# Moving the low-part split of the index queries from the Vector engine to GpSimd, with its own semaphore and a combined wait helper

A Trainium2 kernel in raw Bass, reviewed for correctness before it was run.

## The reference

~~~python
import jax, jax.numpy as jnp
from jax import lax
import numpy as np
D_MODEL = 1024
BATCH = 1
SEQ = 1024
DEPTH = 2
DEC_BATCH = 1
DEC_SEQ = 64
PAST_LEN = 256
CHUNK = 64
MIX_W = D_MODEL
W_A = MIX_W // 2
W_B = MIX_W - W_A
HD_A = 64
N_HEADS_A = W_A // HD_A
N_KV_A = 2
N_IDX = 4
IDX_DIM = 64
MAX_TOPK = 256
HD_B = 128
N_HEADS_B = W_B // HD_B
Q_BLOCK = 128
ROPE_THETA = 10000.0
EPS = 1e-6
IDX_SCALE = (IDX_DIM ** -0.5) * (N_IDX ** -0.5)
IN_SIZES = (W_A, N_KV_A * HD_A, N_KV_A * HD_A, W_A,
            N_IDX * IDX_DIM, IDX_DIM, N_IDX,
            W_B, W_B, W_B, W_B)
IN_W = sum(IN_SIZES)
kernel_name = 'hymba_dsa_retention_stream_step'
def split_cols(p):
    out = []
    o = 0
    for n in IN_SIZES:
        out.append(p[..., o:o + n])
        o += n
    return out
def rms_norm(x, g):
    xf = x.astype(jnp.float32)
    y = xf * lax.rsqrt(jnp.mean(xf * xf, axis=-1, keepdims=True) + EPS)
    return (y * g.astype(jnp.float32)).astype(x.dtype)
def rope(x, pos):
    d = x.shape[-1]
    half = d // 2
    inv = ROPE_THETA ** (-jnp.arange(half, dtype=jnp.float32) * 2.0 / d)
    ang = pos.astype(jnp.float32)[:, None] * inv[None, :]
    cos = jnp.cos(ang)[None, :, None, :]
    sin = jnp.sin(ang)[None, :, None, :]
    xf = x.astype(jnp.float32)
    x1, x2 = xf[..., :half], xf[..., half:]
    return jnp.concatenate([x1 * cos - x2 * sin, x2 * cos + x1 * sin], axis=-1).astype(x.dtype)
def chunk_limit(pos):
    return (pos // CHUNK + 1) * CHUNK
def dsa_attention(q, qi, wi, pos, k, v, ki):
    B, T = q.shape[0], q.shape[1]
    S = k.shape[1]
    topk = min(MAX_TOPK, S // 4)
    qb = min(Q_BLOCK, T)
    nb = T // qb
    key_pos = jnp.arange(S, dtype=jnp.int32)
    def blocks(a):
        return jnp.moveaxis(a.reshape((B, nb, qb) + a.shape[2:]), 1, 0)
    def one_block(args):
        q_b, qi_b, wi_b, pos_b = args
        lim = chunk_limit(pos_b)
        rel = jax.nn.relu(jnp.einsum('bqhd,bsd->bqhs', qi_b, ki).astype(jnp.float32))
        score = jnp.einsum('bqhs,bqh->bqs', rel, wi_b.astype(jnp.float32)) * IDX_SCALE
        score = jnp.where(key_pos[None, None, :] < lim[None, :, None], score, -jnp.inf)
        _, idx = lax.top_k(score, topk)
        valid = idx < lim[None, :, None]
        kg = jax.vmap(lambda a, i: a[i])(k, idx)
        vg = jax.vmap(lambda a, i: a[i])(v, idx)
        qg = q_b.reshape(B, qb, N_KV_A, N_HEADS_A // N_KV_A, HD_A)
        logits = jnp.einsum('bqngd,bqknd->bqngk', qg, kg).astype(jnp.float32) * (HD_A ** -0.5)
        logits = jnp.where(valid[:, :, None, None, :], logits, -jnp.inf)
        p = jax.nn.softmax(logits, axis=-1).astype(v.dtype)
        o = jnp.einsum('bqngk,bqknd->bqngd', p, vg)
        return o.reshape(B, qb, N_HEADS_A * HD_A)
    out = lax.map(one_block, (blocks(q), blocks(qi), blocks(wi), pos.reshape(nb, qb)))
    return jnp.moveaxis(out, 0, 1).reshape(B, T, N_HEADS_A * HD_A)
def retention(q, k, v, s0):
    B, T, H, d = q.shape
    c = min(CHUNK, T)
    nc = T // c
    lg = jnp.log1p(-jnp.exp2(-5.0 - jnp.arange(H, dtype=jnp.float32)))
    i = jnp.arange(c, dtype=jnp.float32)
    diff = i[:, None] - i[None, :]
    dmask = jnp.exp(jnp.where(diff >= 0, diff[None] * lg[:, None, None], -jnp.inf))
    q_dec = jnp.exp((i + 1.0)[:, None] * lg[None, :])
    k_dec = jnp.exp((c - 1.0 - i)[:, None] * lg[None, :])
    s_dec = jnp.exp(c * lg)
    def step(s, blk):
        qc, kc, vc = blk
        att = jnp.einsum('bihd,bjhd->bhij', qc, kc) * dmask[None]
        o = (jnp.einsum('bhij,bjhe->bihe', att, vc)
             + jnp.einsum('bihd,bhde->bihe', qc, s) * q_dec[None, :, :, None])
        s = s * s_dec[None, :, None, None] + jnp.einsum('bjhd,bjhe->bhde', kc * k_dec[None, :, :, None], vc)
        return s, o
    def blocks(a):
        return jnp.moveaxis(a.astype(jnp.float32).reshape(B, nc, c, H, d), 1, 0)
    s, o = lax.scan(step, s0.astype(jnp.float32), (blocks(q), blocks(k), blocks(v)))
    return jnp.moveaxis(o, 0, 1).reshape(B, T, H, d), s
def head_group_norm(o):
    mu = jnp.mean(o, axis=-1, keepdims=True)
    var = jnp.mean(jnp.square(o - mu), axis=-1, keepdims=True)
    return (o - mu) * lax.rsqrt(var + EPS)
def trunk_layer(x, c, pos, w_ada, b_ada, g_pre, w_in, w_out, g_post, past):
    B, T, _ = x.shape
    mod = jax.nn.silu(c) @ w_ada + b_ada
    shift, scale, gate = jnp.split(mod, 3, axis=-1)
    h = rms_norm(x, g_pre) * (1.0 + scale[:, None, :]) + shift[:, None, :]
    q_a, k_a, v_a, gate_a, q_i, k_i, w_i, q_b, k_b, v_b, gate_b = split_cols(h @ w_in)
    q_a = rope(q_a.reshape(B, T, N_HEADS_A, HD_A), pos)
    k_a = rope(k_a.reshape(B, T, N_KV_A, HD_A), pos)
    v_a = v_a.reshape(B, T, N_KV_A, HD_A)
    q_i = rope(q_i.reshape(B, T, N_IDX, IDX_DIM), pos)
    k_i = rope(k_i.reshape(B, T, 1, IDX_DIM), pos)[:, :, 0]
    if past is None:
        k_all, v_all, ki_all = k_a, v_a, k_i
        s0 = jnp.zeros((B, N_HEADS_B, HD_B, HD_B), jnp.float32)
    else:
        k_all = jnp.concatenate([past[0], k_a], axis=1)
        v_all = jnp.concatenate([past[1], v_a], axis=1)
        ki_all = jnp.concatenate([past[2], k_i], axis=1)
        s0 = past[3]
    o_a = dsa_attention(q_a, q_i, w_i, pos, k_all, v_all, ki_all)
    q_b = rope(q_b.reshape(B, T, N_HEADS_B, HD_B), pos)
    k_b = rope(k_b.reshape(B, T, N_HEADS_B, HD_B), pos) * (HD_B ** -0.5)
    v_b = v_b.reshape(B, T, N_HEADS_B, HD_B)
    o_b, s_new = retention(q_b, k_b, v_b, s0)
    o_b = head_group_norm(o_b).reshape(B, T, W_B).astype(x.dtype)
    mixed = jnp.concatenate([o_a * jax.nn.silu(gate_a), o_b * jax.nn.silu(gate_b)], axis=-1)
    y = rms_norm(mixed @ w_out, g_post)
    x = x + gate[:, None, :] * y
    return x, (k_a, v_a, k_i, s_new.astype(x.dtype))
def setup_inputs(seed: int = 0) -> dict:
    key = jax.random.key(seed)
    ks = jax.random.split(key, 16)
    f32 = jnp.float32
    D = D_MODEL
    return {
        'x_prompt': jax.random.normal(ks[0], (BATCH, SEQ, D), f32),
        'x_sample': jax.random.normal(ks[1], (DEC_BATCH, DEC_SEQ, D), f32),
        'cache_k_a': jax.random.normal(ks[2], (DEPTH, DEC_BATCH, PAST_LEN, N_KV_A, HD_A), f32),
        'cache_v_a': jax.random.normal(ks[3], (DEPTH, DEC_BATCH, PAST_LEN, N_KV_A, HD_A), f32),
        'cache_kidx_a': jax.random.normal(ks[4], (DEPTH, DEC_BATCH, PAST_LEN, IDX_DIM), f32),
        'state_s_b': 0.5 * jax.random.normal(ks[5], (DEPTH, DEC_BATCH, N_HEADS_B, HD_B, HD_B), f32),
        'c_prompt': jax.random.normal(ks[6], (BATCH, D), f32),
        'c_sample': jax.random.normal(ks[7], (DEC_BATCH, D), f32),
        'w_ada': 0.5 * (D ** -0.5) * jax.random.normal(ks[8], (DEPTH, D, 3 * D), f32),
        'b_ada': 0.02 * jax.random.normal(ks[9], (DEPTH, 3 * D), f32),
        'g_pre': 1.0 + 0.05 * jax.random.normal(ks[10], (DEPTH, D), f32),
        'w_in': (D ** -0.5) * jax.random.normal(ks[11], (DEPTH, D, IN_W), f32),
        'w_out': (MIX_W ** -0.5) * jax.random.normal(ks[12], (DEPTH, MIX_W, D), f32),
        'g_post': 1.0 + 0.05 * jax.random.normal(ks[13], (DEPTH, D), f32),
    }
def reference(x_prompt, x_sample, cache_k_a, cache_v_a, cache_kidx_a, state_s_b,
              c_prompt, c_sample, w_ada, b_ada, g_pre, w_in, w_out, g_post):
    past_len = cache_k_a.shape[2]
    pos_p = jnp.arange(x_prompt.shape[1], dtype=jnp.int32)
    pos_s = past_len + jnp.arange(x_sample.shape[1], dtype=jnp.int32)
    hp, hs = x_prompt, x_sample
    kp, vp, kip, sp = [], [], [], []
    ksm, vsm, kism, ssm = [], [], [], []
    for l in range(DEPTH):
        hp, (k_n, v_n, ki_n, s_n) = trunk_layer(hp, c_prompt, pos_p, w_ada[l], b_ada[l], g_pre[l],
                                                w_in[l], w_out[l], g_post[l], None)
        kp.append(k_n); vp.append(v_n); kip.append(ki_n); sp.append(s_n)
        hs, (k_n, v_n, ki_n, s_n) = trunk_layer(hs, c_sample, pos_s, w_ada[l], b_ada[l], g_pre[l],
                                                w_in[l], w_out[l], g_post[l],
                                                (cache_k_a[l], cache_v_a[l], cache_kidx_a[l], state_s_b[l]))
        ksm.append(k_n); vsm.append(v_n); kism.append(ki_n); ssm.append(s_n)
    return (hp, hs,
            jnp.stack(kp), jnp.stack(vp), jnp.stack(kip), jnp.stack(sp),
            jnp.stack(ksm), jnp.stack(vsm), jnp.stack(kism), jnp.stack(ssm))
_drawn_inputs = setup_inputs
def setup_inputs(seed=0):
    import zlib
    import numpy as np
    out = dict(_drawn_inputs(seed))
    spreads = {}
    factors = {}
    for name, (base, spread) in spreads.items():
        noise = np.random.default_rng([zlib.crc32(name.encode()), seed]).standard_normal(out[name].shape)
        drawn = base * np.exp(spread * noise) if base else spread * noise
        out[name] = __import__('jax').numpy.asarray(drawn.astype(out[name].dtype))
    for name, factor in factors.items():
        out[name] = (out[name] * factor).astype(out[name].dtype)
    return out
~~~

## The kernel before

This version passed the check below.

Parts that the change does not touch are left out, as marked.

~~~python
from contextlib import ExitStack
import numpy as np
import concourse.bass as bass
from concourse import mybir
ALU = mybir.AluOpType
ACT = mybir.ActivationFunctionType
F32 = mybir.dt.float32
F32R = mybir.dt.float32r
BF16 = mybir.dt.bfloat16
I32 = mybir.dt.int32
P = 128
D = 1024
KT = D // P
DEPTH = 2
SEQ = 1024
DEC = 64
PAST = 256
PT_ = SEQ // P
NT = PT_ + 1
SAMPLE = PT_
CHUNK = 64
HD = 64
TURN_QUARTER = 2
QUARTERS = 4
NKV = 2
GROUP = 4
NHB = 4
TOPK = 256
TOPK_S = min(TOPK, (PAST + DEC) // 4)
EPS = 1e-6
ATT_SCALE = HD ** -0.5
IDX_SCALE = 64 ** -0.5 * 4 ** -0.5
BIG = 2.0 ** 100
LOWEST = -3e38
HUGE = 3.4e38
Q_A, K_A, V_A, G_A, Q_I, Q_B, G_END = 0, 512, 640, 768, 1280, 1604, 3652
KIND = ["idx"] + ["ret"] * NHB + ["gate"] + ["att"] * NKV + ["out"] * 2
WIDTH = [324] + [512] * 5 + [384] * 2 + [512] * 2
NCH = len(KIND)
STEPS = DEPTH * NCH * NT
RET0, GATE, ATT0, OUT0, OUT1 = 1, 5, 6, 8, 9
SAMPLE_KEYS = SEQ
KEY_BLOCKS = PT_ + PAST // P + 1
SAMPLE_BLOCK = KEY_BLOCKS - 1
NKEYS = KEY_BLOCKS * P
SEARCHED = list(range(2, NT))
NS = len(SEARCHED)
ON_ACT = [PT_ - 2, PT_ - 1]
ON_DVE = [t for t in SEARCHED if t not in ON_ACT]
COLUMN = {t: n for n, t in enumerate(ON_DVE + ON_ACT)}
ND, NA = len(ON_DVE), len(ON_ACT)
BITS = 32
COUNTS = BITS * ND
# ... lines 54 to 66 left out
ROPE = ordinals(("idx", "ret", "att"))
RET = ordinals(("ret",))
ATT = ordinals(("att",))
GATES = ordinals(("gate",))
HILO = ordinals(("idx", "att"))
ROPE_STEPS = sorted(ROPE)
RET_STEPS = sorted(RET)
HILO_STEPS = sorted(HILO)
ATT_STEPS = sorted(ATT)
# ... lines 76 to 86 left out
SCORE_COLS = score_offset(NT)
assert SCORE_COLS == NT * 512
XLAG = 2
RAW_TILES = [SAMPLE - 2, SAMPLE - 1, SAMPLE]
# ... lines 91 to 141 left out
EXP_SLOT, TURN_SLOT, VALUE_SLOT, COPY_SLOT, BACK_SLOT = 1, 3, 7, 8, 9
# ... lines 143 to 160 left out
FIRST_GROUPS = (0, 2, 1, 3)
ADA_FIRST = [(0, grp, k) for grp in FIRST_GROUPS for k in range(KT)]
ADA_GROUPS = [(0, 4), (0, 5)] + [(l, grp) for l in range(1, DEPTH) for grp in range(6)]
ADA_LATER = [(l, grp, k) for l, grp in ADA_GROUPS for k in range(KT)]
ADA_QUOTA = {**{t: 4 for t in range(3, NT)},
# ... lines 166 to 173 left out
EARLY_GROUPS = [ada_group(t) for t in range(NT) if ada_group(t) is not None]
# ... lines 175 to 190 left out
RAW = raw_items()
RAW_AT = {item: n for n, item in enumerate(RAW)}
# ... lines 193 to 220 left out
TURNS, LOGITS = plan_units()
TURN_AT = {key: n for n, key in enumerate(TURNS)}
IDX_TURN_AT = {("q", g): n for n, g in enumerate(k for k in range(STEPS) if kind(k) == "idx")}
ATT_LOGITS = [key for key in LOGITS if key[0] == "l" and kind(key[1]) == "att"]
LOGITS = [key for key in LOGITS if key not in set(ATT_LOGITS)]
LOGIT_AT = {key: n for n, key in enumerate(LOGITS)}
ATT_LOGIT_AT = {key: n for n, key in enumerate(ATT_LOGITS)}
PART_AT = {part: n for n, part in enumerate((g, p) for g in ATT_STEPS for p in range(len(att_parts(g))))}
RB = 2
RAWS = 3
RELUS = 4
ADA_SLOTS = 5
WS = 2 * KT - 2
LATE = 2 * KT - WS
ADAS = 8
QUOTAS = (4.75, 4.75)
# ... lines 237 to 261 left out
class Ring:
# ... lines 263 to 266 left out
    def bank(self, key):
        return self.banks[self.place(key)[0]]
    def wait_free(self, eng, key):
        slot, turn = self.place(key)
        if turn:
            eng.wait_ge(self.taken[slot], turn)
    def wait_full(self, eng, key):
        slot, turn = self.place(key)
        eng.wait_ge(self.full[slot], turn + 1)
    def wait_taken(self, eng, key):
        slot, turn = self.place(key)
        eng.wait_ge(self.taken[slot], turn + 1)
    def filled(self, ins, key):
        ins.then_inc(self.full[self.place(key)[0]], 1)
    def take(self, ins, key):
        ins.then_inc(self.taken[self.place(key)[0]], 1)
class Stores:
    def __init__(self, sem):
        self.sem, self.issued = sem, 0
    def add(self, dma):
        dma.then_inc(self.sem, 16)
        self.issued += 16
    def wait(self, eng):
        if self.issued:
            eng.wait_ge(self.sem, self.issued)
def build(nc, x_prompt, x_sample, cache_k_a, cache_v_a, cache_kidx_a, state_s_b, c_prompt, c_sample,
          w_ada, b_ada, g_pre, w_in, w_out, g_post,
# ... lines 294 to 296 left out
    with ExitStack() as ctx:
        def sb(name, shape, dt=F32):
            return ctx.enter_context(nc.sbuf_tensor(name, shape, dt))
        def sem(name):
            return ctx.enter_context(nc.semaphore(name))
        mixed_dram = nc.dram_tensor("mixed_dram", (NT, P, D), F32, kind="Internal").ap()
        gates_dram = nc.dram_tensor("gates_dram", (NT, P, 512), F32, kind="Internal").ap()
        x_dram = nc.dram_tensor("x_dram", (NT, P, D), F32, kind="Internal").ap()
# ... lines 305 to 315 left out
        U = sb("U", [P, 6016])
# ... lines 317 to 400 left out
        def bank(name):
            return ctx.enter_context(nc.psum_tensor(name, [P, 512], F32))
# ... lines 403 to 434 left out
        h_lo_ready = sem("h_lo_ready")
        mix_hi_ready = sem("mix_hi_ready")
        proj_done = sem("proj_done")
        proj_taken = sem("proj_taken")
        low_copied = sem("low_copied")
        sample_summed = sem("sample_summed")
        rope_done = sem("rope_done")
        index_weights_ready = sem("index_weights_ready")
        turn_full = [sem(f"turn_full{n}") for n in range(RB)]
        turn_taken = [sem(f"turn_taken{n}") for n in range(RB)]
        queries_high = sem("queries_high")
        queries_split = sem("queries_split")
        keys_high = sem("keys_high")
        keys_split = sem("keys_split")
        cache_high = sem("cache_high")
        cache_split = sem("cache_split")
        first_quarter = sem("first_quarter")
        idx_turned = sem("idx_turned")
        idx_turn_taken = sem("idx_turn_taken")
        logit_full = [sem(f"logit_full{n}") for n in range(RB)]
        logit_taken = [sem(f"logit_taken{n}") for n in range(RB)]
        att_full = [sem(f"att_full{n}") for n in range(3)]
        att_taken = [sem(f"att_taken{n}") for n in range(3)]
        relu_used = sem("relu_used")
        neg_ready = sem("neg_ready")
# ... lines 460 to 487 left out
        logits = Ring(logit_banks, LOGIT_AT, logit_full, logit_taken)
        att_logits = Ring([*logit_banks, spare], ATT_LOGIT_AT, att_full, att_taken)
        def turns_of(g):
            return idx_turns if kind(g) == "idx" else turns
        def ada_row(n):
            return ada_row_idx if n in EARLY_GROUPS else ada_row_ret
        def ring_of(g):
            return att_logits if kind(g) == "att" else logits
        def cache_ordinal(g):
            return sum(1 for k in range(g + 1) if has_cache_turn(k))
        def splits_before(g):
            return sum(1 for k in HILO if k < g)
        def hidden_half(l, t, u):
            return 2 * (l * NT + t) + u
        def tokens(t):
            return P if t < SAMPLE else DEC
        def x_slot(n):
            return n % 3
        def x_before(n):
            return [m for m in range(n) if x_slot(m) == x_slot(n)]
        def xt(n):
            return third_input if n < NT and x_slot(n) == 2 else xt_slots[x_slot(n)]
        def turned_raw(l, t):
            return l == 0 or t in RAW_TILES
        def diagonal_ordinal(l, t):
            return t if l == 0 else NT + (l - 1) * len(RAW_TILES) + RAW_TILES.index(t)
        def diagonal(l, t):
            return (late_diagonal if l else root_diagonal)[:, t % 2, :]
        def wait_x(eng, n):
            eng.wait_ge(x_landed[x_slot(n)], 16 * (len(x_before(n)) + 1))
        def xn(l, t):
            return xn_slots[t % xns(l)]
# ... lines 520 to 529 left out
        def out_ordinal(g):
            l = lct(g)[0]
            return 1 + (RET[g] + l * NKV * NT if g in RET else (l + 1) * NHB * NT + ATT[g])
        def keys_stored_before(g):
            return 16 * sum(1 for k in HILO if k < g and ROPE[k] % 2 == ROPE[g] % 2)
        def x_ordinal(l, t):
            return (l + 1) * NT + t
        def wait_keys_free(eng, g):
            n = HILO[g]
            last_use = n - n % NT - 2 if n % NT < SAMPLE else n - NT
            for m in {n - 2, last_use}:
                if m >= 0:
                    j = HILO_STEPS[m]
                    t = lct(j)[2]
                    if kind(j) == "att" or t in SEARCHED:
                        held = valid_keys(t) if kind(j) == "idx" else blocks_of(t)[1] * P
                        ring_of(j).wait_full(eng, ("l", j, 3, len(key_parts(held)) - 1))
        def wait_cache_free(eng, g):
            if HILO[g] >= NT:
                j = HILO_STEPS[HILO[g] - NT + 1]
                n = valid_keys(SAMPLE) if kind(j) == "idx" else blocks_of(SAMPLE)[1] * P
                ring_of(j).wait_full(eng, ("l", j, 3, len(key_parts(n)) - 1))
        def raw_value(n):
            return 16 * sum(2 if RAW[m][0] == "w" and KIND[RAW[m][1] // KT % NCH] == "att" else 1
# ... lines 554 to 556 left out
        def _(sp):
# ... lines 558 to 624 left out
            for i in range(-1, STEPS + 2):
# ... lines 626 to 694 left out
                if kind(i - 1) == "att":
# ... lines 696 to 702 left out
                    else:
                        sp.wait_ge(masks_done, l * NS + SEARCHED.index(6) + 1)
                    a = 256 * (c - ATT0)
                    sp.dma_start(gate_in[:, n % 2, :], gates_dram[t, :, a:a + 256]).then_inc(gate_landed[n % 2], 16)
# ... lines 707 to 744 left out
        def _(pe):
# ... lines 746 to 759 left out
            def project(g, quarter):
                C = g // NT
# ... lines 762 to 785 left out
            def dot_keys(i, q):
# ... lines 787 to 800 left out
                for h, p in heads:
                    a, m = parts[p]
                    key = ("l", g, h, p)
                    out, both_halves = ring.bank(key)[:, 0:m], queries[:, HILO[g] % 2, h, :]
                    nc.tensor.matmul(out, both_halves, keys_hi[:, k0 + a:k0 + a + m], start=True, stop=False)
                    ring.filled(nc.tensor.matmul(out, both_halves, keys_lo[:, k0 + a:k0 + a + m],
# ... lines 807 to 814 left out
            def weigh_values(g):
# ... lines 816 to 820 left out
                for p, (a, m) in enumerate(att_parts(g)):
# ... lines 822 to 824 left out
                    for b in range(m // P):
                        kb = a // P + b
                        v = values[:, c - ATT0, first + kb, :]
                        for pair in (0, 1):
                            ins = nc.tensor.matmul(out_bank[HD * pair:HD * pair + HD, 0:256], v,
                                                   probsT[part + pair][:, :, b * P:(b + 1) * P],
                                                   start=(kb == 0), stop=(kb == nblk - 1))
                    ins.then_inc(pv_done, 1)
            def turn_back(g):
                pe.wait_ge(out_taken, out_ordinal(g) + 1)
                turn(("o", g), [out_T[:, b * P:(b + 1) * P] for b in (0, 1)])
            def middle(g, q):
                t = lct(g)[2]
                if q == 0 and (kind(g) == "idx" and t in SEARCHED or kind(g) == "att"):
                    pe.wait_ge(queries_split, HILO[g] + 1)
                    pe.wait_ge(keys_split, HILO[g] + 1)
                    if t == SAMPLE:
                        pe.wait_ge(cache_split, cache_ordinal(g))
                values_first = q == QUARTERS - 1
                if att_head(g + 1, q, TURN_SLOT) is not None and not values_first:
                    turn_probs(att_head(g + 1, q, TURN_SLOT), False)
                if dots_at(g + 1, q):
                    dot_keys(g + 1, q)
                if kind(g) == "ret" and q == 1:
                    turns.wait_taken(pe, ("q", g))
                    qk = qkT[:, RET[g] % 3, :]
                    logits.wait_free(pe, ("att", g))
# ... lines 852 to 967 left out
        def _(act):
# ... lines 969 to 986 left out
            squared = []
            def square(src, total, signal, value, dump):
                if squared:
                    act.wait_ge(*squared[-1])
                nc.scalar.activation(dump, src, ACT.Square, scale=D ** -0.5, accum_out=total).then_inc(signal, 1)
                squared.append((signal, value))
            def split_weights(s):
                n = RAW_AT[("w", s)]
                C = s // KT
# ... lines 996 to 1009 left out
            def take_projection(g):
                l, c, t = lct(g)
                act.wait_ge(proj_done, g + 1)
                src = proj[g % 2]
                if kind(g - 1) == "idx" and kind(g) == "ret":
                    act.wait_ge(proj_taken, g)
                if t == SAMPLE:
                    w = WIDTH[c]
                    if g // NT:
                        act.wait_ge(sample_summed, g // NT)
                    act.wait_ge(rope_done, sum(1 for k in ROPE if k < g))
                    if splits_before(g):
                        act.wait_ge(queries_split, splits_before(g))
                        act.wait_ge(keys_split, splits_before(g))
                    nc.scalar.activation(sample_low[:, 0:w], src[DEC:P, 0:w], ACT.Copy).then_inc(low_copied, 1)
                    act.wait_ge(sample_summed, g // NT + 1)
                if kind(g) in ("idx", "ret", "att"):
                    ro = ROPE[g]
                    if ro >= 4:
                        act.wait_ge(rope_done, ro - 3)
                        if ROPE_STEPS[ro - 4] in RET:
                            act.wait_ge(out_full, RET[ROPE_STEPS[ro - 4]] + 1)
                    dst = rows[:, ro % 4, :]
                if kind(g) == "idx":
                    if l and t == 1:
                        act.wait_ge(x_squared, 2 * NT * (l + 1))
                    if HILO[g] >= 4 and relus_through(g - 4):
                        act.wait_ge(relu_used, relus_through(g - 4))
                    nc.scalar.activation(w_idx[:, t % 4, :], src[:, 320:324], ACT.Copy,
# ... lines 1039 to 1048 left out
                elif kind(g) == "gate":
                    n = GATES[g]
                    before = sum(1 for k in GATES if k < g and lct(k)[2] % 2 == t % 2)
                    if before:
                        act.wait_ge(gate_stored[t % 2], 16 * before)
# ... lines 1054 to 1058 left out
                else:
                    half = c - OUT0
                    if half == 0:
                        dst = y0[:, t, :]
                        if t == 0:
                            act.wait_ge(neg_ready, (ATT[g - 3] + 1) * GROUP)
                    else:
                        dst = y1[t % 2]
                        if t >= 2:
                            act.wait_ge(x_new, l * NT + t - 1)
                    if g == STEPS - 1:
                        square(src[:], squares[:, t, 0, half:half + 1], last_squared, 1, square_dump)
                        nc.scalar.activation(dst, src[:], ACT.Copy).then_inc(proj_taken, 1)
                    else:
                        nc.scalar.activation(dst, src[:], ACT.Copy)
                        square(src[:], squares[:, t, 0, half:half + 1], proj_taken, g + 1, square_dump)
            def square_x(n):
                t = n % NT
# ... lines 1077 to 1080 left out
            def take_turn(g):
# ... lines 1082 to 1084 left out
                if kind(g) == "ret":
                    r = RET[g]
                    if r >= 3:
                        act.wait_ge(out_full, r - 2)
                    turns.take(nc.scalar.activation(qkT[:, r % 3, :], src[:, 0:256], ACT.Copy), ("q", g))
                    t = lct(g)[2]
                    which, h = 3 if t == SAMPLE else 2, lct(g)[1] - RET0
                    if r >= 2:
                        logits.wait_full(act, ("kv", RET_STEPS[r - 2]))
                    nc.scalar.activation(k_dec[:, r % 2, :], turned[:, ROPE[g] % 2, P:2 * P], ACT.Copy,
                                         scale=cols[:, which, h:h + 1]).then_inc(k_dec_ready, 1)
                    return
                n = HILO[g]
                if n:
                    act.wait_ge(queries_split, n)
                    act.wait_ge(keys_split, n)
                ring.take(nc.scalar.activation(raw_turn, src[:, 0:384], ACT.Copy), ("q", g))
                ring.wait_taken(act, ("q", g))
                wait_keys_free(act, g)
                for half in (0, 1):
                    at = slice(HD * half, HD * half + HD)
                    ins = nc.scalar.activation(queries[at, n % 2, half::2, :],
                                               raw_turn[at, 0:256].rearrange("p (h n) -> p h n", n=P), ACT.Copy)
                ins.then_inc(queries_high, 1)
            def take_cache(g):
                turns.wait_full(act, ("cache", g))
                turns.take(nc.scalar.activation(cache_turn, turns.bank(("cache", g))[:, 0:PAST], ACT.Copy),
# ... lines 1112 to 1122 left out
            def copy_out(g):
                act.wait_ge(pv_done, PART_AT[g, len(att_parts(g)) - 1] + 1)
                if ATT[g]:
                    turns.wait_full(act, ("o", ATT_STEPS[ATT[g] - 1]))
                nc.scalar.activation(out_T[:], out_bank[:, 0:256], ACT.Copy).then_inc(out_taken, 1)
            def middle(g, q):
# ... lines 1129 to 1144 left out
                if n is not None:
# ... lines 1146 to 1148 left out
                    if ATT[g] >= 3 and h == 0:
                        act.wait_ge(att_ready, ATT[g] - 2)
                    nc.scalar.activation(probs[n % 4][:, 0:w], probs[n % 4][:, 0:w], ACT.Exp,
                                         bias=neg_max[:, n % 4:n % 4 + 1], scale=ATT_SCALE,
                                         accum_out=row_sum[:, ATT[g] % 3, h:h + 1]).then_inc(probs_ready, 1)
            def test_bit(g):
                l, b = lct(g)[0], tested_bit(g)
                for t in ON_ACT:
# ... lines 1157 to 1159 left out
                    else:
                        act.wait_ge(scored, l * NA + ON_ACT.index(t) + 1)
                        act.wait_ge(relu_used, relu_count[0])
                    if n >= 2:
# ... lines 1164 to 1204 left out
            for i in range(-1, STEPS + 2):
# ... lines 1206 to 1268 left out
                if 4 <= i + 5 < NT:
                    t = i + 5
                    wait_x(act, t)
                    square_x(t)
        @block.gpsimd
        def _(pool):
            def lower_weights(s):
                C = s // KT
                w = WIDTH[C % NCH]
                n = RAW_AT[("w", s)]
                pool.wait_ge(w_hi_ready, s + 1)
                nc.gpsimd.tensor_tensor(w_lo[:, s % WS, 0:w], w_raw[:, n % RAWS, 0:w],
                                        w_hi[:, s % WS, 0:w].bitcast(F32), ALU.subtract).then_inc(w_lo_ready, 1)
            def lower_hidden(l, t):
                for u in (0, 1):
                    pool.wait_ge(h_hi_ready, hidden_half(l, t, u) + 1)
                    nc.gpsimd.tensor_tensor(low_half(t, u), by_slice(xn(l, t)[:, u * 512:(u + 1) * 512], t),
                                            high_half(t, u).bitcast(F32), ALU.subtract).then_inc(h_lo_ready, 1)
            def split_keys(g):
                n, t = HILO[g], lct(g)[2]
                blk = t if t < SAMPLE else SAMPLE_BLOCK
                at = slice(blk * P, (blk + 1) * P)
                turns_of(g).wait_taken(pool, ("q", g))
                wait_keys_free(pool, g)
                nc.gpsimd.tensor_copy(keys_hi[:, at], raw_turn[:, 256:384]).then_inc(keys_high, 1)
                pool.wait_ge(keys_high, n + 1)
                nc.gpsimd.tensor_tensor(keys_lo[:, at], raw_turn[:, 256:384], keys_hi[:, at].bitcast(F32),
                                        ALU.subtract).then_inc(keys_split, 1)
            def split_cache(g):
                n = cache_ordinal(g)
                at = slice(SAMPLE_KEYS, SAMPLE_KEYS + PAST)
                turns.wait_taken(pool, ("cache", g))
                wait_cache_free(pool, g)
                nc.gpsimd.tensor_copy(keys_hi[:, at], cache_turn).then_inc(cache_high, 1)
                pool.wait_ge(cache_high, n)
                nc.gpsimd.tensor_tensor(keys_lo[:, at], cache_turn, keys_hi[:, at].bitcast(F32),
                                        ALU.subtract).then_inc(cache_split, 1)
            roots = [0]
            ret_units = []
            def take_roots(lo, hi):
                n = roots[0]
                pool.wait_ge(means_ready, n + 1)
                nc.gpsimd.tensor_tensor(rstd[:, n % 2, lo:hi], means[:, n % 2, lo:hi],
                                        minus_half[:].to_broadcast([P, hi - lo]), ALU.pow).then_inc(rstd_ready, 1)
                roots[0] += 1
            def gate_retained(g):
                r = RET[g]
                a, b = r % 6 - 2, r % 9 - 2
                unit = ret_units.pop(0)
                pool.wait_ge(rstd_ready, unit + 1)
                for k in range(3):
                    ins = nc.gpsimd.tensor_scalar(o_raw[:, a + k, :], o_raw[:, a + k, :], mean_var[:, a + k, 0:1],
                                                  rstd[:, unit % 2, k:k + 1], ALU.subtract, ALU.mult)
                ins.then_inc(ret_normed, 1)
                pool.wait_ge(ret_normed, r // 3 + 1)
                nc.gpsimd.tensor_tensor(o_raw[:, a:a + 3, :], o_raw[:, a:a + 3, :], gate_b[:, b:b + 3, :],
                                        ALU.mult).then_inc(ret_out, 1)
            def input_diagonal(l, t):
                s, n = t % 2, diagonal_ordinal(l, t)
                pool.wait_ge(x_squared, 2 * (l * NT + t) + 2)
                q = squares[:, t + XLAG, 1, :]
                nc.gpsimd.tensor_scalar(input_mean[:, s, :], q[:, 0:1], q[:, 1:2], EPS, ALU.add,
                                        ALU.add).then_inc(input_summed, 1)
                pool.wait_ge(input_summed, n + 1)
                nc.gpsimd.tensor_tensor(input_root[:, s, :], input_mean[:, s, :], minus_half[:],
                                        ALU.pow).then_inc(input_rooted, 1)
                if t >= 2 and turned_raw(l, t - 2):
                    turns.wait_full(pool, ("h", l, t - 2, 1))
                pool.wait_ge(input_rooted, n + 1)
                nc.gpsimd.tensor_scalar(diagonal(l, t), ident[:], input_root[:, s, :], None,
                                        ALU.mult).then_inc(diagonal_ready, 1)
            nc.gpsimd.memset(silu_c, 0.0).then_inc(ada_zeroed, 1)
            def norm_x(l, t):
                n = l * NT + t
                pool.wait_ge(rstd_ready, roots[0])
                wait_x(pool, n)
                if t >= xns(l):
                    pool.wait_ge(h_lo_ready, hidden_half(l, t - xns(l), 1) + 1)
                else:
                    pool.wait_ge(value_stored, 16 * NKV * NT * l)
                nc.gpsimd.tensor_scalar(xn(l, t), xt(n), rstd[:, (roots[0] - 1) % 2, 1:2], None,
                                        ALU.mult).then_inc(xn_ready, 1)
            nc.gpsimd.memset(minus_half[:], -0.5).then_inc(consts_set, 1)
            pool.wait_ge(consts_set, 1)
            pool.wait_ge(rows_landed, 16 * (4 + 3 * DEPTH))
            input_diagonal(0, 0)
            for s in range(4):
# ... lines 1356 to 1361 left out
            for i in range(-1, STEPS + 2):
# ... lines 1363 to 1374 left out
                    input_diagonal(*raw_rows(i))
                if i < 0:
                    lower_hidden(0, 1)
                if early_slice(i + 1) is not None:
                    lower_weights(early_slice(i + 1))
                for s in late_slices(i + 1):
                    lower_weights(s)
                for l, t in hidden_turns(i - 1):
                    if l == 0 and i >= 0:
                        lower_hidden(l, t)
                if kind(i) in ("idx", "att"):
                    split_keys(i)
                if has_cache_turn(i):
                    split_cache(i)
                if roots_ret(i) is not None:
                    ret_units.append(roots[0])
                    take_roots(0, 3)
                if roots_ret(i - 1) is not None:
                    gate_retained(roots_ret(i - 1))
        @block.vector
        def _(dve):
            done = [0]
            last = [None]
            def do(ins):
                ins.then_inc(dve_done, 1)
                done[0] += 1
                last[0] = (dve_done, done[0])
                return done[0]
            def signal(ins, sem_, value):
                ins.then_inc(sem_, 1)
                last[0] = (sem_, value)
            def take(ring, ins, key):
                ring.take(ins, key)
                slot, turn = ring.place(key)
                last[0] = (ring.taken[slot], turn + 1)
            def fence():
                if last[0] is not None:
                    dve.wait_ge(*last[0])
            units = [0]
            def means_slot():
                return units[0] % 2
            def to_roots(ins):
                units[0] += 1
                signal(ins, means_ready, units[0])
                return units[0] - 1
            def mean_squares(t, lo, hi):
# ... lines 1421 to 1428 left out
            def rope(g):
                l, c, t = lct(g)
                ro = ROPE[g]
                heads, half = (2, 64) if kind(g) == "ret" else (5, 32)
                w = heads * 2 * half
                at = t if t < SAMPLE else PAST // P
                cs = cos_b[:, at, 0:64:64 // half].unsqueeze(1).to_broadcast([P, heads * 2, half])
                sn = sin_b[:, at, :, 0:64:64 // half].unsqueeze(1).to_broadcast([P, heads, 2, half])
                src = rows[:, ro % 4, 0:w]
                if kind(g) == "idx":
                    src = proj[g % 2][:, 0:w]
                    dve.wait_ge(index_weights_ready, l * NT + t + 1)
                else:
                    dve.wait_ge(proj_taken, g + 1)
                if splits_before(g):
                    dve.wait_ge(queries_split, splits_before(g))
                    dve.wait_ge(keys_split, splits_before(g))
                if ro:
                    dve.wait_ge(rope_done, ro)
                do(nc.vector.tensor_tensor(by_cos[:, 0:w].rearrange("p (h n) -> p h n", n=half),
                                           src.rearrange("p (h n) -> p h n", n=half), cs, ALU.mult))
                ins = nc.vector.tensor_tensor(by_sin[:, 0:w].rearrange("p (h s n) -> p h s n", s=2, n=half),
                                              src.rearrange("p (h s n) -> p h s n", s=2, n=half)[:, :, ::-1, :], sn,
                                              ALU.mult)
                if kind(g) == "idx":
                    signal(ins, proj_taken, g + 1)
                else:
                    do(ins)
# ... lines 1457 to 1461 left out
                if kind(g) != "ret":
                    do(nc.vector.tensor_tensor(turned[:, ro % 2, 320:384], by_cos[:, 256:320], by_sin[:, 256:320],
                                               ALU.add))
                signal(nc.vector.tensor_tensor(turned[:, ro % 2, 0:w], by_cos[:, 0:w], by_sin[:, 0:w], ALU.add),
                       rope_done, ro + 1)
            def lower_queries(g):
                n = HILO[g]
                dve.wait_ge(queries_high, n + 1)
                for half in (0, 1):
                    have, other = (slice(HD * h, HD * h + HD) for h in (half, 1 - half))
                    ins = nc.vector.tensor_tensor(queries[other, n % 2, half::2, :],
                                                  raw_turn[have, 0:256].rearrange("p (h n) -> p h n", n=P),
                                                  queries[have, n % 2, half::2, :].bitcast(F32), ALU.subtract)
                    if half == 0:
                        do(ins)
                signal(ins, queries_split, n + 1)
            def weigh_relus(g, q):
                t = lct(g)[2]
                dst = scores(t)
                parts = key_parts(valid_keys(t))
                for h, p in dots_at(g + 1, q):
                    a, m = parts[p]
                    w = w_idx[:, t % 4, h:h + 1]
                    n = relu_count[0]
                    logits.wait_taken(dve, ("l", g, h, p))
                    src, acc = relu[n % RELUS][:, 0:m], dst[:, a:a + m]
                    if h == 0:
                        fence()
                        ins = nc.vector.tensor_scalar(acc, src, w, None, ALU.mult)
                    else:
                        dve.wait_ge(relu_used, weighed[p])
                        ins = nc.vector.scalar_tensor_tensor(acc, src, w, acc, ALU.mult, ALU.add)
                    signal(ins, relu_used, n + 1)
                    weighed[p] = n + 1
                    relu_count[0] += 1
                    if h == 3 and p == len(parts) - 1 and t < SAMPLE:
                        fence()
                        ins = nc.vector.memset(dst[0:CHUNK, (t + 1) * P - CHUNK:(t + 1) * P], LOWEST)
                        if t in ON_ACT:
                            signal(ins, scored, lct(g)[0] * NA + ON_ACT.index(t) + 1)
                        else:
                            do(ins)
# ... lines 1504 to 1751 left out
            def modulate_half(u):
# ... lines 1753 to 1763 left out
                fence()
                signal(nc.vector.scalar_tensor_tensor(pre_scale[:, 0, k, :], pre_scale[:, 0, k, :], 1.0,
                                                      column(0, 1)[:, k, :].to_broadcast([P, 4, 2]),
                                                      ALU.add, ALU.mult), half_ready, u + 1)
# ... lines 1768 to 1774 left out
            for i in range(-1, STEPS + 2):
# ... lines 1776 to 1790 left out
                passes_here = list(search_range(lct(j)[0], j)) if kind(j) in ("ret", "gate") else []
                half = len(passes_here) // 2
                if 0 <= j < STEPS and tested_bit(j) is not None:
                    settle_bit(j)
                for q in range(QUARTERS):
                    if q == 0 and kind(i) in ("idx", "ret", "att"):
                        rope(i)
                    if q == 0:
                        for n in kept + passes_here[:half]:
                            count_pass(n)
                    if q == 0 and last_residual(i):
                        add_residual(lct(i)[0] - 1, SAMPLE, unit)
                    if i >= 0 and kind(i) == "idx" and q < 2:
                        for l, t in hidden_turns(i - 1):
                            take_hidden(l, t, (q,))
                    if q == TURN_QUARTER and kind(i) == "idx":
                        lower_queries(i)
                    if kind(j) == "idx":
                        weigh_relus(j, q)
                    if kind(j) == "ret" and q == 1:
                        retain(j)
                    if kind(j) == "att":
                        row_maxima(j, q)
                    if att_step(i, q, BACK_SLOT) is not None:
                        finish_attention(att_step(i, q, BACK_SLOT))
                    if q == 2 and kind(i - 2) == "ret":
                        measure_retained(i - 2)
                if kind(i) == "att":
                    lower_queries(i)
                if mixed_turn(i):
                    lower_mixed(*mixed_turn(i))
                if kind(i) == "idx":
                    take_group(i)
                behind = passes_here[half:]
                for n in behind[:1]:
                    count_pass(n)
# ... lines 1827 to 1845 left out
                if roots_first(i):
                    l, t, lo, hi = roots_first(i)
                    if not last_residual(i + 1):
                        add_residual(l, t, unit, (1,) if i + 1 == STEPS - 1 else (0, 1))
def rope_tables(half):
    inv = np.float32(10000.0) ** (-np.arange(half, dtype=np.float32) * np.float32(2.0) / np.float32(2 * half))
    ang = np.arange(SEQ, dtype=np.float32)[:, None] * inv.astype(np.float32)[None, :]
# ... lines 1853 to 1867 left out
INS = ["x_prompt", "x_sample", "cache_k_a", "cache_v_a", "cache_kidx_a", "state_s_b", "c_prompt", "c_sample",
       "w_ada", "b_ada", "g_pre", "w_in", "w_out", "g_post"]
OUTS = [(1, SEQ, D), (1, DEC, D),
        (DEPTH, 1, SEQ, NKV, HD), (DEPTH, 1, SEQ, NKV, HD), (DEPTH, 1, SEQ, HD), (DEPTH, 1, NHB, P, P),
        (DEPTH, 1, DEC, NKV, HD), (DEPTH, 1, DEC, NKV, HD), (DEPTH, 1, DEC, HD), (DEPTH, 1, NHB, P, P)]
def kernel(**inputs):
# ... lines 1874 to 1879 left out
    for name, a in [(n, np.ascontiguousarray(inputs[n])) for n in INS] + [(f"t{n}", a) for n, a in enumerate(consts)]:
        arrays[f"in_{name}_dram"] = a
        args.append(nc.dram_tensor(f"in_{name}_dram", a.shape, mybir.dt.from_np(a.dtype), kind="ExternalInput").ap())
    for i, shape in enumerate(OUTS):
        args.append(nc.dram_tensor(f"out_{i}_dram", shape, F32, kind="ExternalOutput").ap())
# ... lines 1885 to 1888 left out
~~~

## The change

The change takes work off the Vector engine in the index steps. The residual of each turned query against its float32r high part is now computed by GpSimd, right after it splits the keys of the same step. A new semaphore, `index_split`, counts the two halves of every index step, while `queries_split` now counts attention steps only. `wait_queries_split` turns an ordinal over both kinds into the matching pair of waits for TensorE, ScalarE and the Vector engine.

~~~diff
--- before.py
+++ after.py
@@ -443,8 +443,9 @@
         turn_full = [sem(f"turn_full{n}") for n in range(RB)]
         turn_taken = [sem(f"turn_taken{n}") for n in range(RB)]
         queries_high = sem("queries_high")
         queries_split = sem("queries_split")
+        index_split = sem("index_split")
         keys_high = sem("keys_high")
         keys_split = sem("keys_split")
         cache_high = sem("cache_high")
         cache_split = sem("cache_split")
@@ -496,8 +497,15 @@
         def cache_ordinal(g):
             return sum(1 for k in range(g + 1) if has_cache_turn(k))
         def splits_before(g):
             return sum(1 for k in HILO if k < g)
+        def wait_queries_split(eng, n):
+            last = [g for g in HILO_STEPS[:n]]
+            index = 2 * sum(1 for g in last if kind(g) == "idx")
+            if index:
+                eng.wait_ge(index_split, index)
+            if len(last) * 2 > index:
+                eng.wait_ge(queries_split, len(last) - index // 2)
         def hidden_half(l, t, u):
             return 2 * (l * NT + t) + u
         def tokens(t):
             return P if t < SAMPLE else DEC
@@ -835,9 +843,9 @@
                 turn(("o", g), [out_T[:, b * P:(b + 1) * P] for b in (0, 1)])
             def middle(g, q):
                 t = lct(g)[2]
                 if q == 0 and (kind(g) == "idx" and t in SEARCHED or kind(g) == "att"):
-                    pe.wait_ge(queries_split, HILO[g] + 1)
+                    wait_queries_split(pe, HILO[g] + 1)
                     pe.wait_ge(keys_split, HILO[g] + 1)
                     if t == SAMPLE:
                         pe.wait_ge(cache_split, cache_ordinal(g))
                 values_first = q == QUARTERS - 1
@@ -1018,9 +1026,9 @@
                     if g // NT:
                         act.wait_ge(sample_summed, g // NT)
                     act.wait_ge(rope_done, sum(1 for k in ROPE if k < g))
                     if splits_before(g):
-                        act.wait_ge(queries_split, splits_before(g))
+                        wait_queries_split(act, splits_before(g))
                         act.wait_ge(keys_split, splits_before(g))
                     nc.scalar.activation(sample_low[:, 0:w], src[DEC:P, 0:w], ACT.Copy).then_inc(low_copied, 1)
                     act.wait_ge(sample_summed, g // NT + 1)
                 if kind(g) in ("idx", "ret", "att"):
@@ -1095,9 +1103,9 @@
                                          scale=cols[:, which, h:h + 1]).then_inc(k_dec_ready, 1)
                     return
                 n = HILO[g]
                 if n:
-                    act.wait_ge(queries_split, n)
+                    wait_queries_split(act, n)
                     act.wait_ge(keys_split, n)
                 ring.take(nc.scalar.activation(raw_turn, src[:, 0:384], ACT.Copy), ("q", g))
                 ring.wait_taken(act, ("q", g))
                 wait_keys_free(act, g)
@@ -1293,8 +1301,20 @@
                 nc.gpsimd.tensor_copy(keys_hi[:, at], raw_turn[:, 256:384]).then_inc(keys_high, 1)
                 pool.wait_ge(keys_high, n + 1)
                 nc.gpsimd.tensor_tensor(keys_lo[:, at], raw_turn[:, 256:384], keys_hi[:, at].bitcast(F32),
                                         ALU.subtract).then_inc(keys_split, 1)
+            def lower_queries(g):
+                n = HILO[g]
+                done = 2 * sum(1 for k in HILO if k < g and kind(k) == "idx")
+                pool.wait_ge(queries_high, n + 1)
+                pool.wait_ge(keys_split, n + 1)
+                for half in (0, 1):
+                    have, other = (slice(HD * h, HD * h + HD) for h in (half, 1 - half))
+                    nc.gpsimd.tensor_tensor(queries[other, n % 2, half::2, :],
+                                            raw_turn[have, 0:256].rearrange("p (h n) -> p h n", n=P),
+                                            queries[have, n % 2, half::2, :].bitcast(F32),
+                                            ALU.subtract).then_inc(index_split, 1)
+                    pool.wait_ge(index_split, done + half + 1)
             def split_cache(g):
                 n = cache_ordinal(g)
                 at = slice(SAMPLE_KEYS, SAMPLE_KEYS + PAST)
                 turns.wait_taken(pool, ("cache", g))
@@ -1383,8 +1403,10 @@
                     if l == 0 and i >= 0:
                         lower_hidden(l, t)
                 if kind(i) in ("idx", "att"):
                     split_keys(i)
+                if kind(i) == "idx":
+                    lower_queries(i)
                 if has_cache_turn(i):
                     split_cache(i)
                 if roots_ret(i) is not None:
                     ret_units.append(roots[0])
@@ -1440,9 +1462,9 @@
                     dve.wait_ge(index_weights_ready, l * NT + t + 1)
                 else:
                     dve.wait_ge(proj_taken, g + 1)
                 if splits_before(g):
-                    dve.wait_ge(queries_split, splits_before(g))
+                    wait_queries_split(dve, splits_before(g))
                     dve.wait_ge(keys_split, splits_before(g))
                 if ro:
                     dve.wait_ge(rope_done, ro)
                 do(nc.vector.tensor_tensor(by_cos[:, 0:w].rearrange("p (h n) -> p h n", n=half),
@@ -1473,9 +1495,9 @@
                                                   raw_turn[have, 0:256].rearrange("p (h n) -> p h n", n=P),
                                                   queries[have, n % 2, half::2, :].bitcast(F32), ALU.subtract)
                     if half == 0:
                         do(ins)
-                signal(ins, queries_split, n + 1)
+                signal(ins, queries_split, ATT[g] + 1)
             def weigh_relus(g, q):
                 t = lct(g)[2]
                 dst = scores(t)
                 parts = key_parts(valid_keys(t))
@@ -1802,10 +1824,8 @@
                         add_residual(lct(i)[0] - 1, SAMPLE, unit)
                     if i >= 0 and kind(i) == "idx" and q < 2:
                         for l, t in hidden_turns(i - 1):
                             take_hidden(l, t, (q,))
-                    if q == TURN_QUARTER and kind(i) == "idx":
-                        lower_queries(i)
                     if kind(j) == "idx":
                         weigh_relus(j, q)
                     if kind(j) == "ret" and q == 1:
                         retain(j)
~~~

## The check

The check is the build for the chip, then a run in the instruction-level simulator with its race detector on. The run must end, and the outputs must be finite and agree with the reference within bounds. The ways it can end:

A. it passes
B. a data race: two accesses to the same memory (SBUF, PSUM or DRAM) that nothing orders, a PSUM bank conflict among them
C. a semaphore race: a wait that different increments can meet, or an increment or clear that is not ordered with a wait and can change what the wait sees
D. deadlock or hang: instructions wait on each other for ever, whether the build finds the cycle, the simulator stops, or the run times out
E. NaN or inf turns up in an output or on the way
F. wrong values: finite, but they differ from the reference by more than the check allows
G. a read of memory that was never written or still holds another tile's data, or an access out of bounds
H. the build refuses the kernel: no space, an operand or instruction that the hardware rules do not allow, or a check of the builder such as low-precision accumulation
I. the chip stops the program with an error

## The review, before the run

**Counts.** Steps run chunk by chunk, so `HILO` ordinals 0–8 are layer 0 index, 9–26 attention, 27–35 layer 1 index and 36–53 attention.
- `wait_queries_split(eng, n)` asks for `index_split >= 2 * #idx` and `queries_split >= #att`. At n=9 that is 18 and no attention wait, at n=27 it is 18 and 18, and at n=36 it is 36 and 18.
- GpSimd adds 2 per index step, unsearched tiles included. Its own waits, `done + half + 1`, run 1 to 36.
- The Vector engine signals `ATT[g] + 1`. `ATT` is a global ordinal, so the value that `fence()` later waits on is the true count.
- Each semaphore has one incrementing engine. The two `index_split` increments are separated by a wait, so no wait can be met by a different increment.

**`raw_turn`.** ScalarE writes it. GpSimd now reads columns 0:256 as well as 256:384. The next write follows `wait_queries_split(act, n)` and `keys_split`. `rope` and the `sample_low` copy got the same replacement, so a buffer sharing that memory stays guarded.

**`queries[:, n % 2]`.**
- The high parts go to heads `half::2` on one partition half, and the low parts to the same heads on the other half. The two GpSimd instructions therefore touch disjoint elements.
- RAW on the high part is covered by `pool.wait_ge(queries_high, n + 1)`; the increment sits on ScalarE's second copy.
- WAR against TensorE's reads of n-2 is covered because ScalarE runs `wait_keys_free` before raising `queries_high`.
- Where the engine doing the low part changes (n=9, n=27 and n=36), the next ScalarE `take_turn` waits on the correct semaphore, so slot reuse stays ordered.
- TensorE waits for both halves before `dot_keys`.

**GpSimd against itself.** The Trainium skill's "GPSIMD Engine Reference" says consecutive Pool instructions are no barrier between the Q7 cores. These instructions read one partition half and write the other. The code waits on `keys_split` before them and on `index_split` after each, so neither half relies on program order.

**Deadlock.**
- Every changed consumer wait is followed by a wait on `keys_split` for the same ordinal. GpSimd raises `keys_split` immediately before the new block, so these consumers already waited for GpSimd up to that block.
- The added dependency is `queries_high`. After the `raw_turn` copy, ScalarE needs only its own completion and `wait_keys_free`, which `split_keys` already waits for.
- Nothing in that chain waits for `index_split` of the current step.

**Lost Vector-engine edges.**
- Consumers of `queries_split` used to be ordered after the Vector engine's first quarters of trip i. ScalarE regains that at the next `take_turn` through `rope_done` and the turn.
- TensorE has a short window without it. The visible buffers there use ring or ready semaphores: logits, turns, `proj`, hidden halves.
- `fence()` no longer sees the removed instructions. At head 0 it follows `rope`, `take_hidden` or an earlier `relu_used`, and at head 3 it follows `relu_used`, so `weigh_relus` never needed them.
- An omitted alias in `U`, or an omitted wait on the old `queries_split` numbering, would break this. Every visible use is converted.

**Shapes, dtype, numerics.** The operand views equal the former Vector-engine ones, `[64, 2, 128]`. Both inputs start on the same partition. GpSimd already writes float32r results in `keys_lo` and `w_lo` with the same subtraction. No operand is in PSUM. One more semaphore should fit, though the full count is not visible.

**Least trusted place.** The GpSimd `tensor_tensor` reads partitions 0:64 and writes 64:128, and the reverse. The other visible GpSimd tensor work keeps one partition range. A 64-partition operand starting at 0 or 64 looks addressable, and nothing shown refuses different starts for input and output. A builder rule against it would be H, and a simulator that modelled it otherwise would be F. The second doubt is an ordering in omitted code that rested on the old Vector-engine signal.

Chances: A 0.77, B 0.08, C 0.02, D 0.04, E 0.005, F 0.03, G 0.01, H 0.04, I 0.005.

Forecast: A

## The result

The version passed the check. It also gave the right result on a Trainium2 chip.

## An earlier try

An earlier version of this change failed with a data race:

~~~text
RaceCondition: Serialization hazard (Pool instruction with Q7 core 4 writing SBUF partitions 64-79 then Pool instruction with Q7 core 0 writing SBUF partitions 64-79): the earlier instruction is Pool instruction #40 and engine Pool is only synchronized with Pool instructions through #39 when the current instruction issues; two Q7 cores both reading, or both writing, the same 16 SBUF partitions at the same time can corrupt data and hang the Pool engine (seen on trn2 hardware). Make the Pool engine wait for the earlier instruction's completion before it issues the current one.
Earlier instruction:
I-16735 :  PL TensorTensor wait:S[keys_high]>=1 out=[dt.float32r@keys_lo_set:[[1408, 128], [1, 128]]] in=[dt.float32@by_cos_sin_set+256:[[640, 128], [1, 128]], dt.float32@keys_hi_set:[[1408, 128], [1, 128]]] op=AluOpType.subtract  update:S[keys_split]++1
Current instruction:
I-16737 :  PL TensorTensor wait:S[queries_high]>=1 out=[dt.float32r@queries_set+65536:[[1024, 64], [256, 2], [1, 128]]] in=[dt.float32@by_cos_sin_set:[[640, 64], [1, 256]], dt.float32@queries_set:[[1024, 64], [256, 2], [1, 128]]] op=AluOpType.subtract  update:S[index_split]++1
~~~

From that version to this one:

~~~diff
--- before.py
+++ after.py
@@ -1298,25 +1298,28 @@
                 at = slice(blk * P, (blk + 1) * P)
                 turns_of(g).wait_taken(pool, ("q", g))
                 wait_keys_free(pool, g)
                 nc.gpsimd.tensor_copy(keys_hi[:, at], raw_turn[:, 256:384]).then_inc(keys_high, 1)
                 pool.wait_ge(keys_high, n + 1)
                 nc.gpsimd.tensor_tensor(keys_lo[:, at], raw_turn[:, 256:384], keys_hi[:, at].bitcast(F32),
                                         ALU.subtract).then_inc(keys_split, 1)
             def lower_queries(g):
                 n = HILO[g]
+                done = 2 * sum(1 for k in HILO if k < g and kind(k) == "idx")
                 pool.wait_ge(queries_high, n + 1)
+                pool.wait_ge(keys_split, n + 1)
                 for half in (0, 1):
                     have, other = (slice(HD * h, HD * h + HD) for h in (half, 1 - half))
                     nc.gpsimd.tensor_tensor(queries[other, n % 2, half::2, :],
                                             raw_turn[have, 0:256].rearrange("p (h n) -> p h n", n=P),
                                             queries[have, n % 2, half::2, :].bitcast(F32),
                                             ALU.subtract).then_inc(index_split, 1)
+                    pool.wait_ge(index_split, done + half + 1)
             def split_cache(g):
                 n = cache_ordinal(g)
                 at = slice(SAMPLE_KEYS, SAMPLE_KEYS + PAST)
                 turns.wait_taken(pool, ("cache", g))
                 wait_cache_free(pool, g)
                 nc.gpsimd.tensor_copy(keys_hi[:, at], cache_turn).then_inc(cache_high, 1)
                 pool.wait_ge(cache_high, n)
                 nc.gpsimd.tensor_tensor(keys_lo[:, at], cache_turn, keys_hi[:, at].bitcast(F32),
                                         ALU.subtract).then_inc(cache_split, 1)
~~~

## Which parts matter

Each of these was run through the same check:

- the change without its part at lines 1022 to 1099 (from `act.wait_ge(queries_split, splits_before(g))`) of the kernel before: deadlocked ("DeadlockException: Deadlock detected! / simulate(): machine quiescent with 9 timeline(s) still parked — deadlock: /   core 0 I-12213: parked on SemWait { wait: SyncWait { sync_type: semaphore, id: 156, ant_name: Some("queries_split"), wait_mode: sem_ge_imm, wait_value: Some(1), wait_reg: None }, receive_overhead_ns: 4 }")

## Why

**GpSimd against itself.** This is the place the earlier try decides. That version lacked `pool.wait_ge(keys_split, n + 1)` and `pool.wait_ge(index_split, done + half + 1)`, and it failed with a serialization hazard.
- The printed waits `keys_high>=1` and `queries_high>=1` mean n = 0, the first index step. The output offset 65536 is 64 rows of 1024, so the current instruction is the one for `half` 0.
- The earlier instruction subtracts into `keys_lo` on 128 partitions, and core 4 writes partitions 64–79. The next one reads partitions 0–63 and writes 64–127, and the report has core 0 writing partitions 64–79.
- The two outputs are different tensors. The clash is over which core writes a group of 16 partitions, so disjoint addresses do not help.
- `pool.wait_ge(keys_high, n + 1)` completes only the copy into `keys_hi`. The wait on `keys_split` is what completes the `keys_lo` subtraction before the crossing write.

The wait after each half orders half 0 before half 1, and half 1 before whatever Pool instruction follows. The reported pair comes before the first `index_split` wait of the block, so without the `keys_split` wait it would stay unordered. No run leaves out the `index_split` waits alone, so their need is not shown by a run.

**Changed meaning of `queries_split`.** The Vector engine now raises it only in attention steps, through `signal(ins, queries_split, ATT[g] + 1)`. The first of these is step 54, since six chunks of nine tiles come before it.

The run that keeps the old ScalarE waits deadlocked with a timeline parked on `queries_split` at value 1. That value fits `act.wait_ge(queries_split, n)` in `take_turn` for n = 1, the second index step. In code order that ScalarE wait stands long before the Vector engine's first increment. To get there the Vector engine needs later ScalarE work, such as `index_weights_ready` and `proj_taken`, which lies behind the wait. The message does not name the parked engine, and the trip loops are partly left out, so the exact cycle is inferred.

**The pair of counts.** `wait_queries_split` takes the first n split steps. It asks for two `index_split` increments per index step and one `queries_split` increment per attention step.
- n = 9 gives 18 and no attention wait.
- n = 10 gives 18 and 1.
- n = 28 gives 20 and 18.

GpSimd runs `lower_queries` for every index step, searched or not, so these totals are reached. If the helper asked for one count per index step instead of two, a consumer could pass before half 1 finished (not run).

**`raw_turn` used again.** The tool text shows that `raw_turn` is the front of `by_cos_sin_set`, a set named after the Vector engine's rope products. GpSimd already read columns 256:384 of it and now reads columns 0:256 as well. `wait_queries_split(dve, splits_before(g))` and the `keys_split` wait after it hold the next `rope` back until GpSimd has read. ScalarE's next copy into `raw_turn` has the same pair. Dropping the Vector engine's wait could leave a write racing GpSimd's read (not run).

**`queries` slot.** RAW on the high part is ordered by `pool.wait_ge(queries_high, n + 1)`, raised on ScalarE's second copy. WAR against TensorE is ordered because ScalarE runs `wait_keys_free` before those copies. TensorE reads only after `wait_queries_split(pe, HILO[g] + 1)`.

**`fence()`.** It waits on the value passed to `signal`, so the old `n + 1` would have asked for 10 at the first attention step, where the count is 1. That could have hung the Vector engine (not run).

## On a chip

Little is left open for the result itself, since this version also gave the right result on a Trainium2 chip. The need for the waits rests on the Trainium skill's "GPSIMD Engine Reference", which says consecutive Pool instructions do not order the Q7 cores, and on the tool message, which says the hazard was seen on trn2 hardware. No run shown tells what the chip does with the version that lacks the waits.

## The review in hindsight

The forecast was right. The step that decided it was "These instructions read one partition half and write the other. The code waits on `keys_split` before them and on `index_split` after each, so neither half relies on program order." The earlier try failed exactly where the first of these waits was missing.

The counts were worked with numbers at 9, 27 and 36. They agree with the run that kept ScalarE's old waits and deadlocked.

One true sentence needs a limit. "The two GpSimd instructions therefore touch disjoint elements" holds, but it does not order the Q7 cores; the review took that order from the waits. The tool's report shows that disjoint elements are not the criterion between Q7 cores: `keys_lo` and `queries` do not overlap at all, and the pair was still refused because two cores write the same 16 partitions. The review's least trusted place, the crossing of partition halves, was well chosen. It asked there only about addressing rules and modelling, not about which core writes which partitions.

## What to carry to other kernels

When a GpSimd instruction reads one partition range and writes another, check the Pool instructions before and after it by the 16-partition groups each core touches, not by tensor or address alone. Put a semaphore wait on the earlier instruction wherever two cores could meet. When part of a semaphore's increments moves to another engine, recount every wait on the old semaphore: one group left unconverted here deadlocked.
